# A change to a kernel

A Trainium2 kernel in raw Bass. Each change is traced through the code before it is run; then its result is given, and at the end why.

## The inputs

From the reference program:

~~~python
D_MODEL = 1024
BATCH = 1
SEQ = 512
DEPTH = 4
N_MIXERS = 3
EXPAND = 2
D_INNER = EXPAND * D_MODEL
CONF_KERNEL = 31
SHORT_KERNEL = 3
FOX_HEADS = 16
FOX_HEAD_DIM = D_INNER // FOX_HEADS
Q_BLOCK = 128
NORM_EPS = 1e-6
N_A = (DEPTH + 2) // 3
N_B = (DEPTH + 1) // 3
N_C = DEPTH // 3
DEPTH_2 = 1
HEAD_DIM = 64
N_HEADS_A = 8
N_IDX_HEADS = 8
IDX_DIM = 32
TOPK_TOKENS = 256
N_HEADS_B = 8
N_KV_GROUPS_B = 2
HEADS_PER_GROUP = N_HEADS_B // N_KV_GROUPS_B
CMP_BLOCK = 32
CMP_STRIDE = 16
CMP_HIDDEN = 128
SLC_BLOCK = 64
N_SLC_BLOCKS = 16
WINDOW = 512
FORCED_SCORE = 1.0e4
N_BUCKETS = 32
MAX_DISTANCE = 128
D_FF = 4 * D_MODEL
Q_BLOCK_A = 128
Q_BLOCK_B = 64
EPS = 1e-6
W_QA = N_HEADS_A * HEAD_DIM
W_KA = HEAD_DIM
W_VA = HEAD_DIM
W_QI = N_IDX_HEADS * IDX_DIM
W_KI = IDX_DIM
W_WI = N_IDX_HEADS
W_QB = N_HEADS_B * HEAD_DIM
W_KVB = 6 * N_KV_GROUPS_B * HEAD_DIM
W_GB = 3 * N_HEADS_B
W_GATE = 2 * D_MODEL
_drawn_inputs = setup_inputs
def setup_inputs(seed=0):
    out = dict(first_inputs(seed))
    for name, value in second_inputs(seed + 1).items():
        if name != "x":
            out[name + "_2"] = value
    return out
def setup_inputs(seed=0):
    import zlib
    import numpy as np
    out = dict(_drawn_inputs(seed))
    spreads = {}
    factors = {'a_conv_b': 3.935,
     'a_ln_b': 7.112,
     'b_q_norm': 3.692,
     'b_k_norm': 4.119,
     'norm_mix_2': 5.909,
     'cmp_pe_k_2': 8.0,
     'cmp_pe_v_2': 4.081,
     'norm_mlp_2': 3.504,
     'norm_final_2': 2.719}
    for name, (base, spread) in spreads.items():
        noise = np.random.default_rng([zlib.crc32(name.encode()), seed]).standard_normal(out[name].shape)
        drawn = base * np.exp(spread * noise) if base else spread * noise
        out[name] = __import__('jax').numpy.asarray(drawn.astype(out[name].dtype))
    for name, factor in factors.items():
        out[name] = (out[name] * factor).astype(out[name].dtype)
    return out
~~~

## The kernel

This version passes the check below. Parts that the changes do not touch are left out, as marked.

~~~python
from contextlib import ExitStack
import numpy as np
import concourse.bass as bass
from concourse import mybir
ALU = mybir.AluOpType
ACT = mybir.ActivationFunctionType
F32 = mybir.dt.float32
F32R = mybir.dt.float32r
P = 128
T = 512
NB = T // P
D = 1024
KD = D // P
E = 2048
KE = E // P
EPS = 1e-6
# ... lines 17 to 23 stand in the diff
def flat(waits):
    for w in waits:
        if w is None:
            continue
        if isinstance(w, list):
            yield from flat(w)
        else:
            yield w
class Queue:
    def __init__(self, sem):
        self.sem, self.n, self.ops, self.seen = sem, 0, [], {}
    def wait(self, *waits):
        for sem, value in flat(waits):
            if self.seen.get(sem, 0) < value:
                self.seen[sem] = value
                self.ops.append((None, sem, value))
    def do(self, fn, *waits):
        self.wait(*waits)
        self.n += 1
        self.ops.append((fn, self.sem, 1))
        return (self.sem, self.n)
# ... lines 45 to 47 left out
    def dma(self, out, in_, line, *waits):
        self.wait(*waits)
        line.n += 16
        self.ops.append((lambda e: e.dma_start(out, in_), line.sem, 16))
        return (line.sem, line.n)
    def play(self, eng):
        for fn, sem, value in self.ops:
            if fn is None:
                eng.wait_ge(sem, value)
            elif sem is None:
# ... lines 58 to 60 left out
class Line:
    def __init__(self, sem):
        self.sem, self.n = sem, 0
class Bank:
    def __init__(self, t):
        self.t, self.free = t, []
# ... lines 67 to 70 left out
def build_program(nc, x, a_norm, a_w_in, a_conv_w, a_conv_b, a_ln_g, a_ln_b, a_w_out, b_norm,
# ... lines 72 to 75 left out
    with ctx:
        def sb(name, cols, dt=F32):
            return ctx.enter_context(nc.sbuf_tensor(name, [P, cols], dt))
# ... lines 79 to 82 left out
        X = sb("X", KD * T)
        WR = sb("WR", 2 * 2048)
        HH = sb("HH", 8 * T, F32R)
        HL = sb("HL", 8 * T, F32R)
        WH = sb("WH", 2 * 2048, F32R)
        WL = sb("WL", 2 * 2048, F32R)
        identr = sb("identr", P, F32R)
        causr = sb("causr", P, F32R)
# ... lines 91 to 96 stand in the diff
        SM = sb("SM", 512)
        HT = sb("HT", 2 * T)
        SQ = sb("SQ", 2 * T)
        DG = sb("DG", 2 * T)
        AR = sb("AR", 21500)
        banks = [Bank(ctx.enter_context(nc.psum_tensor(f"ps{i}", [P, T], F32))) for i in range(8)]
# ... lines 103 to 109 left out
        def t3(ap, a):
            return ap.rearrange("p (a b) -> p a b", a=a)
        def xs(k):
            return X[:, k * T:(k + 1) * T]
        def ar(o, n=T):
            return AR[:, o:o + n]
        small_at = [0]
        def small(n):
            if small_at[0] + n > 512:
                small_at[0] = 0
            o = small_at[0]
            small_at[0] += n
            return SM[:, o:o + n]
        def mms(group, *waits):
            pe.wait(*waits)
            for n, (o, l, r, st, sp_) in enumerate(group):
                fn = lambda e, o=o, l=l, r=r, st=st, sp_=sp_: e.matmul(
                    o, l, r, start=st, stop=sp_, skip_group_check=True)
                if n == len(group) - 1:
                    return pe.do(fn)
                pe.quiet(fn)
        def transposes(group, *waits):
            pe.wait(*waits)
            for n, (o, i, idn) in enumerate(group):
                fn = lambda e, o=o, i=i, idn=idn: e.transpose(o, i, idn)
                if n == len(group) - 1:
                    return pe.do(fn)
                pe.quiet(fn)
        def activ(o, i, f, *waits, **kw):
            return act.do(lambda e: e.activation(o, i, f, **kw), *waits)
        def copy_a(o, i, *waits, **kw):
            return activ(o, i, ACT.Copy, *waits, **kw)
        def tt(q, o, a, b, op, *waits):
            return q.do(lambda e: e.tensor_tensor(o, a, b, op), *waits)
        def ts(q, o, a, s1, s2, op0, op1, *waits):
            if op1 is None:
                return q.do(lambda e: e.tensor_scalar(o, a, s1, None, op0), *waits)
            return q.do(lambda e: e.tensor_scalar(o, a, s1, s2, op0, op1), *waits)
        def stt(o, a, s, b, op0, op1, *waits):
            return dve.do(lambda e: e.scalar_tensor_tensor(o, a, s, b, op0, op1), *waits)
        def copy_v(o, i, *waits):
            return dve.do(lambda e: e.tensor_copy(o, i), *waits)
        def copy_p(o, i, *waits):
            return pool.do(lambda e: e.tensor_copy(o, i), *waits)
        specs = []
        def cols(w, *runs):
            specs.append(("in", w, runs))
        def rows(w, k0):
# ... lines 158 to 163 stand in the diff
            for i in range(KE // 2):
                cols(a_w_in[j], (2 * E + 256 * i, 256))
            for k in range(0, KE, 2):
                rows(a_w_out[j], k)
        layer_a_chunks(0)
        cols(b_w_in[0], (4 * E, 16))
# ... lines 170 to 177 stand in the diff
        for i in range(KE):
            cols(c_w_in[0], (2 * E + i * P, P), (i * P, P))
            cols(c_w_in[0], (E + i * P, P), (3 * E + i * P, P))
        for k in range(0, KE, 2):
            rows(c_w_out[0], k)
        layer_a_chunks(1)
        w2in = w_in[0]
        KV = 1448
        cols(w2in, (KV, 256))
        cols(w2in, (640, 256))
        cols(w2in, (512, 64), (512, 64), (896, 32), (896, 32), (896, 32), (896, 32))
        cols(w2in, (KV + 384, 128), (576, 64), (928, 8))
# ... lines 190 to 202 left out
        for i in range(16):
            cols(w_mlp_in[0], (256 * i, 256))
# ... lines 205 to 208 left out
        def halves(kind, tile, i, width):
            t = tile[:, (i % 2) * 2048:(i % 2 + 1) * 2048]
            if kind == "in":
                t = t.rearrange("p (k c) -> p k c", k=8)
                if width <= 128:
                    return [t[:, :, 0:width]]
                return [t[:, :, 0:128], t[:, :, 128:width]]
# ... lines 216 to 221 stand in the diff
                return
            kind, w, what = specs[i]
            c = chunks[i] = Chunk()
            slot = WR[:, (i % 2) * 2048:(i % 2 + 1) * 2048]
            before = chunks[i - 2].taken if i >= 2 else []
            c.width = 256
            if kind == "in":
                dst = slot.rearrange("p (k c) -> p k c", k=8)
                src = w.rearrange("(k p) n -> p k n", p=P)
                o = 0
                for c0, n in what:
                    c.landed = sp.dma(dst[:, :, o:o + n], src[:, :, c0:c0 + n], l_w[i % 2], before)
                    o += n
                c.width = o
            elif kind == "out":
# ... lines 237 to 243 stand in the diff
                return
            c, kind = chunks[i], specs[i][0]
            last = chunks[i - 2].used if i >= 2 else []
            raw = halves(kind, WR, i, c.width)
            c.hi, c.lo = halves(kind, WH, i, c.width), halves(kind, WL, i, c.width)
            c.ready = []
            for r, h, l in zip(raw, c.hi, c.lo):
                a = copy_a(h, r, c.landed, last)
                b = tt(pool, l, r, h, ALU.subtract, a, last)
                c.ready.append([a, b])
            c.taken = [a, b]
            load(i + 2)
        def next_chunk():
            i = at[0]
            at[0] += 1
            if i == 0:
                split(0)
            split(i + 1)
            return chunks[i]
        ready_h = [None] * 8
        def hs(tile, k, sl=slice(0, T)):
            return tile[:, k * T + sl.start:k * T + sl.stop]
        def gemm(c, half, o, *waits):
            group = []
            for k in range(8):
                for n, (w, h) in enumerate(((c.hi, HH), (c.hi, HL), (c.lo, HH))):
                    group.append((o, w[half][:, k, :], hs(h, k), k == 0 and n == 0, k == 7 and n == 2))
            pe.wait(c.ready[half], *waits)
            for k in range(8):
                last = mms(group[3 * k:3 * k + 3], ready_h[k])
            return last
        def gemm_tokens(c, half, tb, o, *waits):
            group = []
            sl = slice(tb * P, (tb + 1) * P)
            for k in range(8):
                for n, (h, w) in enumerate(((HH, c.hi), (HL, c.hi), (HH, c.lo))):
                    group.append((o, hs(h, k, sl), w[half][:, k, :], k == 0 and n == 0, k == 7 and n == 2))
            return mms(group, c.ready[half], ready_h, *waits)
        def rsqrt_small(src, n, scale, use_ln, *waits):
            v, s, y, a, b, c, r = (small(n) for _ in range(7))
            t0 = ts(dve, v, src, scale, EPS, ALU.mult, ALU.add, *waits)
            if use_ln:
                t1 = activ(s, v, ACT.Ln, t0)
                t2 = activ(y, s, ACT.Exp, t1, scale=-0.5)
            else:
                t1 = activ(s, v, ACT.Sqrt, t0)
                t2 = dve.do(lambda e: e.reciprocal(y, s), t1)
            t3_ = tt(dve, a, y, v, ALU.mult, t2)
            t4 = tt(dve, b, a, y, ALU.mult, t3_)
            t5 = ts(dve, c, b, -0.5, 1.5, ALU.mult, ALU.add, t4)
            return r, tt(dve, r, y, c, ALU.mult, t5), t0
        sq_free = [None, None]
        dg_free = [None, None]
        counts = {"sq": 0, "dg": 0, "ht": 0}
        ht_free = [None, None]
        def sq_slot():
            i = counts["sq"] % 2
            counts["sq"] += 1
            return i, SQ[:, i * T:(i + 1) * T]
# ... lines 303 to 316 stand in the diff
        def mean_square(bank):
            for k in range(KD):
                i, sq = sq_slot()
                a = activ(sq, xs(k), ACT.Square, x_ready[k], sq_free[i])
                sq_free[i] = t = column_sums(bank[:, 0:NB], sq, k == 0, k == KD - 1, a, bank.free)
            return rsqrt_small(bank[:, 0:NB], NB, 1.0 / D, False, t)
        def normalise(g):
# ... lines 324 to 330 stand in the diff
                ht = HT[:, i * T:(i + 1) * T]
                m = stt(ht, xs(k), g[:, k:k + 1], bc[:, :], ALU.mult, ALU.mult, b, ht_free[i], x_ready[k])
                a = copy_a(hs(HH, k), ht, m, h_free[0])
                l = tt(dve if k % 2 == 0 else pool, hs(HL, k), ht, hs(HH, k), ALU.subtract, a, m, h_free[0])
                ht_free[i] = [a, l]
                ready_h[k] = [a, l]
            bc.free = [m]
        def project(nk, tile):
            slot_free = [h_free[0]] * 8
            c = None
            for k in range(nk):
                src, made = tile(k)
# ... lines 343 to 347 left out
                for n in range(8):
                    sl = slice(n * P, (n + 1) * P)
                    b = banks[n]
                    t = mms([(b[:, :], c.hi[k % 2][:, sl], hs(HH, s), k == 0, False),
                             (b[:, :], c.hi[k % 2][:, sl], hs(HL, s), False, False),
                             (b[:, :], c.lo[k % 2][:, sl], hs(HH, s), False, k == nk - 1)],
                            c.ready[k % 2], a, l, b.free if k == 0 else None)
                    if k == nk - 1:
                        x_ready[n] = tt(dve, xs(n), xs(n), b[:, :], ALU.add, t)
                        b.free = [x_ready[n]]
                slot_free[s] = t
                c.used = t
# ... lines 360 to 371 stand in the diff
        xin = ar(0, NB * D)
        sA, sB = ar(4096, P), ar(4224, P)
        sC = ar(4352, 8 * P)
        va = {}
        o = 0
# ... lines 377 to 417 left out
        b.free = [v2]
        for j in range(2):
# ... lines 420 to 422 left out
            v3 = copy_v(CW[:, j * 496:(j + 1) * 496], b[:, 0:496], t)
            b.free = [v3]
        vecs = [v1, v2, v3]
        b1, b2 = banks[4], banks[6]
# ... lines 427 to 429 left out
        t1 = copy_v(gd[0:16, 0:T], b1[0:16, :], t)
        t2 = copy_v(gd[0:16, T:NDIST], b2[0:16, 0:P], t)
        b1.free, b2.free = [t1], [t2]
        scratch = nc.dram_tensor("bias_by_distance", (16, NDIST), F32).ap()
        bias_out = pool.dma(scratch, gd[0:16, :], l_b, t2)
        pool.wait(bias_out)
        VQ = sb("VQ", 1)
        bq_t = ts(dve, VQ[:, :], va["q_norm"], P ** -0.5, None, ALU.mult, None, v1)
        def layer_a(j):
            normalise(va["a_norm"][:, 8 * j:8 * j + 8])
            U = [ar(i * UW, UW) for i in range(KE)]
            Z = [ar(KE * UW + i * T) for i in range(KE)]
# ... lines 442 to 478 stand in the diff
                        c0 = stt(b[:, :], tap(k), w(k, i), b[:, :], ALU.mult, ALU.add, c0, pads)
                        yield
# ... lines 481 to 498 stand in the diff
                        next(work[0])
# ... lines 500 to 518 stand in the diff
                for half in range(2):
                    n = 2 * i + half
                    b = banks[n % 4]
# ... lines 522 to 553 stand in the diff
        LP = {}
        lp_free = {}
        def softmax_rows(key, logits, bias, n, at_, made, bank):
            p = LP["tiles"][at_][:, 0:n]
            neg = small(1)
            t = dve.do(lambda e: e.tensor_tensor_reduce(p, logits, bias, -1.0, 3e38, ALU.add, ALU.min, neg),
                       made, lp_free.get(at_))
            bank.free = [t]
            ssum = LP["sums"][key]
            return p, activ(p, p, ACT.Exp, t, scale=-1.0, bias=neg, accum_out=ssum)
        def layer_b():
            normalise(va["b_norm"])
            o = 0
            def take(n):
                nonlocal o
# ... lines 569 to 577 stand in the diff
            KN = [take(T) for _ in range(2)]
            CB = [take(T) for _ in range(2)]
            NEGC = take(T)
            SELH = take(2 * P)
            LF = take(64)
            FB = take(16)
            tri = RAW[0]
            fb = pool.dma(FB, bass.AP(b_f_bias.tensor, 0, [[0, P], [1, 16]]), l_b2, h_free[0])
            g = pool.do(lambda e: e.memset(tri, 1.0), h_free[0])
            tri_ready = pool.do(lambda e: e.affine_select(out=tri[:, 0:P], in_=tri[:, 0:P], compare_op=ALU.is_ge,
                                                          fill=0.0, base=0, pattern=[[1, P]],
                                                          channel_multiplier=-1), g)
            c = next_chunk()
            b = banks[5]
            for tb in range(NB):
                t = gemm_tokens(c, 0, tb, b[:, tb * 16:(tb + 1) * 16], b.free)
            c.used = t
            f, ab, ex, mn = take(64), take(64), take(64), take(64)
            for tb in range(NB):
                t1 = tt(dve, f[:, tb * 16:(tb + 1) * 16], b[:, tb * 16:(tb + 1) * 16], FB, ALU.add, t, fb)
            b.free = [t1]
            t2 = activ(ab, f, ACT.Abs, t1)
            t2 = activ(ex, ab, ACT.Exp, t2, scale=-1.0)
# ... lines 601 to 612 stand in the diff
                for half in range(2):
                    n = 2 * i + half
                    b = banks[n % 4]
                    t = gemm(c, half, b[:, :], b.free)
# ... lines 617 to 653 stand in the diff
                for half, (s, sq, made) in enumerate(st.sq):
# ... lines 655 to 681 stand in the diff
                st.sums = small(4)
                LP["sums"] = [st.sums[:, i:i + 1] for i in range(4)]
                st.p = []
                for i in range(NB):
                    n = (i + 1) * P
                    b = banks[4 + i % 2]
                    t = mms([(b[:, 0:n], QN[s][:, i * P:(i + 1) * P], KN[s][:, 0:n], True, False),
                             (b[:, i * P:n], identr[:, :], causr[:, :], False, True)], st.q, st.k, consts, b.free)
                    st.p.append(softmax_rows(i, b[:, 0:n], CB[s][:, 0:n], n, i, [t, st.cb], b))
                qn_free[s] = kn_free[s] = t
                cb_free[s] = b.free
                st.rinv = small(4)
# ... lines 694 to 748 stand in the diff
            project(KE, lambda i: (Z[i], z_ready[i]))
        def layer_c():
            normalise(va["c_norm"])
            Y = [ar(i * T) for i in range(KE)]
            o = KE * T
            cs = [ar(o + i * T) for i in range(2)]
            zs = [ar(o + (2 + i) * T) for i in range(2)]
            cu = [ar(o + 4 * T + i * (T + 2), T + 2) for i in range(2)]
            pads = [pool.do(lambda e, i=i: e.memset(cu[i][:, 0:2], 0.0), h_free[0]) for i in range(2)]
            w = lambda k, i: va["c_conv"][:, k * 16 + i:k * 16 + i + 1]
            done = [None] * KE
            for i in range(KE):
# ... lines 761 to 763 left out
                b0, b1, b2, b3 = banks[4 * s:4 * s + 4]
                t0 = gemm(c, 0, b0[:, :], b0.free)
# ... lines 766 to 783 left out
        def second():
            normalise(va["norm_mix"])
            o = 0
            def take(n):
                nonlocal o
                o += n
                return ar(o - n, n)
# ... lines 791 to 812 left out
            base = o
            PT = take(1280)
            LP["tiles"] = [take((i % 4 + 1) * P) for i in range(8)]
# ... lines 816 to 825 left out
            off = [0, 128, 384, 768]
            done1 = [h_free[0], x_ready]
            def table_load(h0, *waits):
                src = bass.AP(scratch.tensor, h0 * NDIST, [[1, P], [NDIST, 8], [1, T]])
                return pool.dma(t3(B, 8), src, l_b, bias_out, *waits)
            b_ready = table_load(8, done1)
            def hidden_in(w1, pe_, ln, *waits):
                src = w1[0].rearrange("(l d) n -> d l n", d=64)
                w3 = W1.rearrange("p (l n) -> p l n", l=32)
                pool.dma(w3[0:64, :, :], src, ln, *waits)
# ... lines 836 to 842 left out
            t0 = gemm(c, 0, banks[0][:, :], banks[0].free)
# ... lines 844 to 850 left out
            def compress(src, src_ready, w_ready, dst):
# ... lines 852 to 865 left out
                for g in range(2):
                    sl = slice(64 * g, 64 * g + 64)
# ... lines 868 to 914 left out
            bv = b[:, 0:288].rearrange("p (b c) -> p b c", b=NB)
# ... lines 916 to 968 left out
            def pump(n):
                while n > 0 and work:
                    try:
                        next(work[0])
                        n -= 1
                    except StopIteration:
                        work.pop(0)
# ... lines 976 to 1080 left out
                def turn(i):
                    n = (i + 1) * P
                    b = banks[6 + i % 2]
                    t = transposes([(b[:, k * P:(k + 1) * P], u.p[i][0][:, k * P:(k + 1) * P], ident[:, :])
                                    for k in range(i + 1)], u.pn[i], b.free)
                    lp_free[u.at + i] = t
                    e = copy_a(PT[:, off[i]:off[i] + n], b[:, 0:n], t, pt_free[0])
                    b.free = [e]
                    ev.append(e)
                def pv(i):
                    ot = u.o[u.row:u.row + 64, i * P:(i + 1) * P]
                    group = []
                    if u.compressed:
                        r = 32 * (u.h % 4)
                        g = u.h // 4
                        group.append((ot, CV[r:r + 32, g * 64:(g + 1) * 64],
                                      PCT[r:r + 32, g * T + i * P:g * T + (i + 1) * P], i == 0, False))
                    for k in range(i + 1):
                        group.append((ot, u.v(k), PT[:, off[i] + k * P:off[i] + (k + 1) * P],
                                      u.first and i == 0 and k == 0 and not u.compressed, k == i))
                    return mms(group, ev[i], u.v_ready, cv, pct_ready, u.o.free if u.first else None)
# ... lines 1102 to 1268 left out
def kernel(**inputs):
# ... lines 1270 to 1273 left out
    for name in _INS:
        a = np.ascontiguousarray(inputs[name])
        arrays[f"in_{name}"] = a
        args.append(nc.dram_tensor(f"in_{name}", a.shape, mybir.dt.from_np(a.dtype), kind="ExternalInput").ap())
    onehot = np.zeros((33, NDIST), np.float32)
    ends = BUCKET_AT[1:] + [NDIST]
    for n, (first, end) in enumerate(zip(BUCKET_AT, ends)):
# ... lines 1281 to 1283 left out
    args.append(nc.dram_tensor("in_onehot", onehot.shape, mybir.dt.float32, kind="ExternalInput").ap())
    args.append(nc.dram_tensor("out_y", (1, T, D), mybir.dt.float32, kind="ExternalOutput").ap())
# ... lines 1286 to 1288 left out
~~~

## The check

Each version is built for the chip and then run in the instruction-level simulator with its race detector on. The run must end, and the outputs must be finite and agree with the reference within bounds. A version can fail by a data race, a semaphore race, a deadlock, NaN or inf, wrong values, a read of memory that it has not written, or a refusal by the build. The simulator fills memory that was never written with NaN and refuses most reads of bytes that still belong to an earlier tile. The race detector takes semaphore waits and drains, with what follows from them, as order. Queue order serves between TensorE's matmuls and transposes, except in the row-tile case below; on another engine it does not order a compute instruction's write after an earlier compute instruction's read, whatever the distance. It also counts as data races, when nothing orders them, two engines on one PSUM bank and 32-partition quadrant, reads included; two matmuls from different row tiles of one tiling mode into one bank and quadrant; and two Pool instructions in which different Q7 cores both read or both write the same 16 partitions, the cores being counted from each operand's start partition. A wait on an engine's compute instruction covers its earlier compute instructions. Most reads of SBUF or PSUM bytes last written under another tensor's name are refused, padding included.

## Change 1, to the kernel above

~~~diff
--- before.py
+++ after.py
@@ -17,7 +17,7 @@
 NEG = -1e30
 TAPS = 31
 PAD = TAPS - 1
-POOL_TAPS = 4
+POOL_TAPS = 6
 UW = T + PAD
 BUCKET_AT = list(range(17)) + [19, 21, 24, 27, 31, 35, 40, 46, 52, 59, 67, 77, 87, 99, 113]
 NDIST = T + P
@@ -91,6 +91,8 @@
         MR = sb("MR", 1280, F32R)
         ident = sb("ident", P)
         ones = sb("ones", P)
+        centre = sb("centre", P)
+        ST = sb("ST", 208)
         VA = sb("VA", 112)
         VB = sb("VB", 96)
         CW = sb("CW", 2 * 496)
@@ -158,6 +160,8 @@
             specs.append(("out", w, k0))
         def wide(w, c0):
             specs.append(("wide", w, c0))
+        def deep(w, c0, k0):
+            specs.append(("deep", w, (c0, k0)))
         def layer_a_chunks(j):
             for i in range(KE):
                 cols(a_w_in[j], (i * P, P), (E + i * P, P))
@@ -170,8 +174,9 @@
         for i in range(KE // 2):
             cols(b_w_in[0], (3 * E + 256 * i, 256))
         for h in range(16):
-            if h % 2 == 0:
-                cols(b_w_in[0], (2 * E + h * P, 256))
+            if h % 4 == 0:
+                deep(b_w_in[0], 2 * E + h * P, 0)
+                deep(b_w_in[0], 2 * E + h * P, 4)
             cols(b_w_in[0], (h * P, P), (E + h * P, P))
         for k in range(0, KE, 2):
             rows(b_w_out[0], k)
@@ -216,6 +221,8 @@
             t = t.rearrange("p (k c) -> p k c", k=2 if kind == "out" else 4)
             if kind == "out":
                 return [t[:, 0, :], t[:, 1, :]]
+            if kind == "deep":
+                return [t[:, 0:2, :], t[:, 2:4, :]]
             return [t[:, :, 0:256], t[:, :, 256:512]]
         def load(i):
             if i >= len(specs):
@@ -237,7 +244,8 @@
                 src = w.rearrange("(k p) n -> p k n", p=P)[:, what:what + 2, :]
                 c.landed = sp.dma(slot.rearrange("p (k c) -> p k c", k=2), src, l_w[i % 2], before)
             else:
-                src = w.rearrange("(k p) n -> p k n", p=P)[:, :, what:what + 512]
+                c0, k0 = what if kind == "deep" else (what, 0)
+                src = w.rearrange("(k p) n -> p k n", p=P)[:, k0:k0 + 4, c0:c0 + 512]
                 c.landed = sp.dma(slot.rearrange("p (k c) -> p k c", k=4), src, l_w[i % 2], before)
         def split(i):
             if i >= len(specs):
@@ -303,14 +311,16 @@
         def column_sums(o, tile, first, last, *waits):
             return mms([(o[:, tb:tb + 1], tile[:, tb * P:(tb + 1) * P], ones[:, 0:1], first and tb == 0, last)
                         for tb in range(NB)], *waits)
-        def spread(col, o, ready, *waits):
+        def diagonal(col, ready):
             i = counts["dg"] % 2
             counts["dg"] += 1
             dg = DG[:, i * T:(i + 1) * T]
-            for tb in range(NB):
-                t = ts(dve, dg[:, tb * P:(tb + 1) * P], ident[:, :], col[:, tb:tb + 1], None, ALU.mult, None,
-                       ready, dg_free[i])
-            dg_free[i] = mms([(o, ones[:, :], dg, True, True)], t, *waits)
+            made = tt(dve, t3(dg, NB), ident[:, :].unsqueeze(1).broadcast_to([P, NB, P]),
+                      col.unsqueeze(2).broadcast_to([P, NB, P]), ALU.mult, ready, dg_free[i])
+            return i, dg, made
+        def spread(diag, o, *waits):
+            i, dg, made = diag
+            dg_free[i] = mms([(o, ones[:, :], dg, True, True)], made, *waits)
             return dg_free[i]
         x_ready = [None] * KD
         h_free = [None]
@@ -324,7 +334,7 @@
             st, bc = banks[6], banks[7]
             r, t, read = mean_square(st)
             st.free = [read]
-            b = spread(r, bc[:, :], t, bc.free)
+            b = spread(diagonal(r, t), bc[:, :], bc.free)
             for k in range(KD):
                 i = counts["ht"] % 2
                 counts["ht"] += 1
@@ -360,12 +370,15 @@
             h_free[0] = t
         g0 = pool.do(lambda e: e.memset(ident[:, :], 0.0))
         pool.do(lambda e: e.memset(ones[:, :], 1.0))
+        gc = pool.do(lambda e: e.memset(centre[:, :], -1.0 / P))
         SM0 = HT[:, 0:P]
         g0 = pool.do(lambda e: e.memset(SM0, 0.0))
         g1 = pool.do(lambda e: e.affine_select(out=ident[:, :], in_=ident[:, :], compare_op=ALU.not_equal, fill=1.0,
                                                base=0, pattern=[[-1, P]], channel_multiplier=1), g0)
         g2 = pool.do(lambda e: e.affine_select(out=SM0, in_=SM0, compare_op=ALU.is_ge, fill=NEG,
                                                base=0, pattern=[[-1, P]], channel_multiplier=1), g0)
+        pool.do(lambda e: e.affine_select(out=centre[:, :], in_=centre[:, :], compare_op=ALU.not_equal,
+                                          fill=1.0 - 1.0 / P, base=0, pattern=[[-1, P]], channel_multiplier=1), gc)
         g3 = copy_p(identr[:, :], ident[:, :], g1)
         consts = copy_p(causr[:, :], SM0, g2)
         ht_free[0] = consts
@@ -442,37 +455,54 @@
             o = KE * (UW + T)
             sig = [ar(o + i * T) for i in range(2)]
             acc1 = [ar(o + (2 + i) * T) for i in range(2)]
-            prod = [ar(o + (4 + i) * T) for i in range(2)]
-            pacc = ar(o + 6 * T)
+            prod = [ar(o + (4 + i) * T) for i in range(3)]
+            pacc = [ar(o + (7 + i) * T) for i in range(2)]
             w = lambda k, i: CW[:, j * 496 + k * 16 + i:j * 496 + k * 16 + i + 1]
             vec = lambda name, i: vb[name][:, 16 * j + i:16 * j + i + 1]
             pads = pool.do(lambda e: e.memset(AR[:, 0:KE * UW].rearrange("p (i u) -> p i u", i=KE)[:, :, 0:PAD], 0.0),
                            h_free[0], x_ready)
             sig_free = [None, None]
             acc1_free = [None, None]
-            state = {"pacc": None, "prod": [None, None], "np": 0, "sum": None}
+            pacc_free = [None, None]
+            prod_free = [None] * 3
+            n_prod = [0]
             conv_done = [None] * KE
             u_ready = [None] * KE
-            sums = banks[6]
+            sums, centred = banks[6], banks[7]
+            class Side:
+                def __init__(self, i):
+                    self.i, self.k, self.c0 = i, 0, None
+                def step(self):
+                    i = self.i
+                    u, b, pa = U[i], banks[4 + i % 2], pacc[i % 2]
+                    if self.k == 0:
+                        self.c0 = activ(b[:, :], u[:, PAD:], ACT.Identity, u_ready[i], vecs, b.free,
+                                        scale=w(PAD, i), bias=vec("conv_b", i))
+                        self.q = ts(pool, pa, u[:, 0:T], w(0, i), None, ALU.mult, None, u_ready[i], pads,
+                                    pacc_free[i % 2])
+                    elif self.k < POOL_TAPS:
+                        n = n_prod[0] % 3
+                        n_prod[0] += 1
+                        a = copy_a(prod[n], u[:, self.k:self.k + T], prod_free[n], pads, scale=w(self.k, i))
+                        prod_free[n] = self.q = tt(pool, pa, pa, prod[n], ALU.add, a, self.q)
+                    self.k += 1
+                def finish(self):
+                    while self.k < POOL_TAPS:
+                        self.step()
+            sides = {}
             def conv(i):
                 u = U[i]
                 tap = lambda k: u[:, k:k + T]
                 b = banks[4 + i % 2]
                 s1 = acc1[i % 2]
-                c0 = activ(b[:, :], tap(PAD), ACT.Identity, u_ready[i], vecs, b.free,
-                           scale=w(PAD, i), bias=vec("conv_b", i))
-                q = ts(pool, pacc, tap(0), w(0, i), None, ALU.mult, None, u_ready[i], pads, state["pacc"])
-                for k in range(1, POOL_TAPS):
-                    n = state["np"] % 2
-                    state["np"] += 1
-                    a = copy_a(prod[n], tap(k), state["prod"][n], pads, scale=w(k, i))
-                    q = tt(pool, pacc, pacc, prod[n], ALU.add, a, q)
-                    state["prod"][n] = q
-                yield
+                if i not in sides:
+                    sides[i] = Side(i)
+                sides[i].finish()
+                c0 = sides[i].c0
                 mid = (POOL_TAPS + PAD) // 2
                 ks0 = list(range(mid, PAD))
                 ks1 = list(range(POOL_TAPS, mid))
-                c1 = None
+                c1, n = None, 0
                 while ks0 or ks1:
                     if ks0:
                         k = ks0.pop(0)
@@ -481,18 +511,24 @@
                     if ks1:
                         k = ks1.pop(0)
                         if c1 is None:
-                            c1 = stt(s1, tap(k), w(k, i), pacc, ALU.mult, ALU.add, q, acc1_free[i % 2])
-                            state["pacc"] = c1
+                            c1 = stt(s1, tap(k), w(k, i), pacc[i % 2], ALU.mult, ALU.add, sides[i].q,
+                                     acc1_free[i % 2], pads)
+                            pacc_free[i % 2] = c1
                         else:
                             c1 = stt(s1, tap(k), w(k, i), s1, ALU.mult, ALU.add, c1)
                         yield
+                    n += 1
+                    if n > 1 and n % 2 == 0 and i + 1 < KE and u_ready[i + 1] is not None:
+                        if i + 1 not in sides:
+                            sides[i + 1] = Side(i + 1)
+                        sides[i + 1].step()
                 m = tt(dve, u[:, PAD:], b[:, :], s1, ALU.add, c0, c1)
                 b.free = [m]
                 acc1_free[i % 2] = m
                 conv_done[i] = m
-                state["sum"] = column_sums(sums[:, 0:NB], u[:, PAD:], i == 0, i == KE - 1, m, sums.free)
                 yield
             work = []
+            stats = {"n": 0, "last": None}
             def pump(n):
                 while n > 0 and work:
                     try:
@@ -500,19 +536,43 @@
                         n -= 1
                     except StopIteration:
                         work.pop(0)
+            def statistics(behind):
+                while stats["n"] < KE - behind and conv_done[min(stats["n"] + behind, KE - 1)] is not None:
+                    i = stats["n"]
+                    stats["n"] += 1
+                    u = U[i][:, PAD:]
+                    first = sums.free if i == 0 else None
+                    mms([(sums[:, 4 * i + tb:4 * i + tb + 1], u[:, tb * P:(tb + 1) * P], ones[:, 0:1],
+                          i == 0 and tb == 0, True) for tb in range(NB)], conv_done[i], first)
+                    t = mms([(centred[:, :], centre[:, :], u, True, True)], centred.free)
+                    s, sq = sq_slot()
+                    a = activ(sq, centred[:, :], ACT.Square, t, sq_free[s])
+                    centred.free = [a]
+                    if stats["last"] is not None:
+                        squares()
+                    stats["last"] = (i, s, sq, a)
+                if stats["n"] == KE and stats["last"] is not None:
+                    squares()
+            def squares():
+                i, s, sq, a = stats["last"]
+                stats["last"] = None
+                sq_free[s] = stats["sum"] = mms(
+                    [(sums[:, 64 + tb:65 + tb], sq[:, tb * P:(tb + 1) * P], ones[:, 0:1], False, i == KE - 1)
+                     for tb in range(NB)], a)
             for i in range(KE):
                 c = next_chunk()
                 bv, bg = banks[2 * (i % 2)], banks[2 * (i % 2) + 1]
-                tv = gemm(c, 0, bv[:, :], bv.free)
                 tg = gemm(c, 1, bg[:, :], bg.free)
-                c.used = tg
                 s = activ(sig[i % 2], bg[:, :], ACT.Sigmoid, tg, sig_free[i % 2])
                 bg.free = [s]
+                tv = gemm(c, 0, bv[:, :], bv.free)
+                c.used = tv
                 u_ready[i] = tt(dve, U[i][:, PAD:], bv[:, :], sig[i % 2], ALU.mult, tv, s)
                 bv.free = [u_ready[i]]
                 sig_free[i % 2] = u_ready[i]
+                statistics(2)
                 work.append(conv(i))
-                pump(17)
+                pump(16)
             z_ready = [None] * KE
             for i in range(KE // 2):
                 c = next_chunk()
@@ -522,32 +582,40 @@
                     t = gemm(c, half, b[:, :], b.free)
                     z_ready[n] = activ(Z[n], b[:, :], ACT.Silu, t)
                     b.free = [z_ready[n]]
+                    statistics(2)
                     pump(9)
                 c.used = t
             h_free[0] = t
             pump(10 ** 6)
-            mu, rs = small(NB), None
-            m = ts(dve, mu, sums[:, 0:NB], 1.0 / E, None, ALU.mult, None, state["sum"])
-            sums.free = [m]
-            bc = banks[7]
-            mb = spread(mu, bc[:, :], m, bc.free)
-            d_ready = [None] * KE
-            for i in range(KE):
-                u = U[i][:, PAD:]
-                d_ready[i] = tt(dve, u, u, bc[:, :], ALU.subtract, mb, state["sum"])
-                s, sq = sq_slot()
-                a = activ(sq, u, ACT.Square, d_ready[i], sq_free[s])
-                sq_free[s] = t = column_sums(sums[:, 0:NB], sq, i == 0, i == KE - 1, a, sums.free)
-            bc.free = [d_ready[KE - 1]]
-            r, t, read = rsqrt_small(sums[:, 0:NB], NB, 1.0 / E, False, t)
-            sums.free = [read]
-            t = spread(r, bc[:, :], t, bc.free)
-            rb = sig[0]
-            rb_ready = copy_a(rb, bc[:, :], t, sig_free[0])
-            bc.free = [rb_ready]
+            statistics(0)
+            mu = ST[:, 0:4]
+            dev, var, d2 = ST[:, 8:72], ST[:, 4:8], ST[:, 72:136]
+            mr = ST[:, 136:140]
+            own = ST[:, 140:204]
+            q = ts(dve, own, sums[:, 0:64], 1.0 / P, None, ALU.mult, None, stats["sum"])
+            q = dve.do(lambda e: e.tensor_reduce(mu, own.rearrange("p (i b) -> p b i", b=NB), mybir.AxisListType.X,
+                                                 ALU.add), q)
+            qm = ts(dve, mu, mu, 1.0 / KE, None, ALU.mult, None, q)
+            q = tt(dve, t3(dev, KE), t3(own, KE), mu.unsqueeze(1).broadcast_to([P, KE, NB]), ALU.subtract, qm)
+            q = tt(dve, d2, dev, dev, ALU.mult, q)
+            q = dve.do(lambda e: e.tensor_reduce(var, d2.rearrange("p (i b) -> p b i", b=NB), mybir.AxisListType.X,
+                                                 ALU.add), q)
+            q = stt(var, var, float(P), sums[:, 64:68], ALU.mult, ALU.add, q)
+            sums.free = [q]
+            r, t, read = rsqrt_small(var, NB, 1.0 / E, False, q)
+            b0, b1 = banks[0], banks[1]
+            q = tt(dve, mr, mu, r, ALU.mult, t, qm)
+            t0 = spread(diagonal(r, t), b0[:, :], b0.free)
+            t1 = spread(diagonal(mr, q), b1[:, :], b1.free)
+            rb, mb = sig[0], sig[1]
+            rb_ready = copy_a(rb, b0[:, :], t0, sig_free[0])
+            b0.free = [rb_ready]
+            mb_ready = copy_a(mb, b1[:, :], t1, sig_free[1])
+            b1.free = [mb_ready]
             def tile(i):
                 u = U[i][:, PAD:]
-                t = tt(dve, u, u, rb, ALU.mult, rb_ready, d_ready[i])
+                t = tt(dve, u, u, rb, ALU.mult, rb_ready, stats["sum"])
+                t = tt(dve, u, u, mb, ALU.subtract, mb_ready, t)
                 t = activ(u, u, ACT.Silu, t, scale=vec("ln_g", i), bias=vec("ln_b", i))
                 return u, tt(dve, u, u, Z[i], ALU.mult, t, z_ready[i])
             project(KE, tile)
@@ -569,9 +637,9 @@
                 o += n
                 return ar(o - n, n)
             Z = [take(T) for _ in range(KE)]
-            V = [take(NB * 256) for _ in range(2)]
+            V = [take(NB * T) for _ in range(2)]
             PT = [take(1280) for _ in range(2)]
-            LP["tiles"] = [take(T) for _ in range(5)]
+            LP["tiles"] = [take((i + 1) * P) for i in range(NB)]
             lp_free.clear()
             RAW = [take(T) for _ in range(2)]
             QN = [take(T) for _ in range(2)]
@@ -601,12 +669,7 @@
             t2 = activ(ab, ex, ACT.Ln, t2, bias=1.0)
             t3_ = ts(dve, mn, f, 0.0, None, ALU.min, None, t1)
             t4 = tt(dve, LF, mn, ab, ALU.subtract, t2, t3_)
-            b = banks[6]
-            t = mms([(b[0:16, tb * P:T], LF[:, tb * 16:(tb + 1) * 16], tri[:, 0:T - tb * P], tb == 0, tb == NB - 1)
-                     for tb in range(NB)], t4, tri_ready, b.free)
-            negc = copy_a(NEGC[0:16, :], b[0:16, :], t, scale=-1.0)
-            b.free = [negc]
-            raw_free = [t, None]
+            raw_free = [None, None]
             z_ready = [None] * KE
             for i in range(KE // 2):
                 c = next_chunk()
@@ -617,37 +680,52 @@
                     z_ready[n] = activ(Z[n], b[:, :], ACT.Silu, t)
                     b.free = [z_ready[n]]
                 c.used = t
+                if i == 1:
+                    b = banks[6]
+                    t = mms([(b[0:16, tb * P:T], LF[:, tb * 16:(tb + 1) * 16], tri[:, 0:T - tb * P],
+                              tb == 0, tb == NB - 1) for tb in range(NB)], t4, tri_ready, b.free)
+                    negc = copy_a(NEGC[0:16, :], b[0:16, :], t, scale=-1.0)
+                    b.free = [negc]
+                    raw_free[0] = t
             v_ready, v_free = [None, None], [None, None]
             qn_free, kn_free = [None, None], [None, None]
             cb_free, sel_free = [None, None], [None, None]
             pt_free = [None, None]
             heads = {}
             def values(h):
-                c = next_chunk()
-                s = (h // 2) % 2
-                v3 = V[s].rearrange("p (b c) -> p b c", b=NB)
-                done = []
-                for half in range(2):
-                    b = banks[half]
+                s = (h // 4) % 2
+                for part_ in range(2):
+                    c = next_chunk()
                     for tb in range(NB):
-                        t = gemm_tokens(c, half, tb, b[:, tb * P:(tb + 1) * P], b.free)
-                    e = copy_a(v3[:, :, half * P:(half + 1) * P], b[:, :].rearrange("p (b c) -> p b c", b=NB),
-                               t, v_free[s])
-                    b.free = [e]
-                    done.append(e)
-                c.used = t
-                v_ready[s] = done
+                        b = banks[tb]
+                        sl = slice(tb * P, (tb + 1) * P)
+                        group = []
+                        for kk in range(4):
+                            k = 4 * part_ + kk
+                            wh, wl = c.hi[kk // 2][:, kk % 2, :], c.lo[kk // 2][:, kk % 2, :]
+                            for n, (x_, w_) in enumerate(((HH, wh), (HH, wl), (HL, wh))):
+                                group.append((b[:, :], hs(x_, k, sl), w_, k == 0 and n == 0, k == 7 and n == 2))
+                        t = mms(group, c.ready, ready_h, b.free)
+                        if part_ == 1:
+                            e = (copy_v if tb % 2 else copy_a)(V[s][:, tb * T:(tb + 1) * T], b[:, :], t, v_free[s])
+                            b.free = [e]
+                            done = v_ready[s] if tb else []
+                            v_ready[s] = done + [e]
+                    c.used = t
             def part(h, half):
                 st = heads[h]
                 b = banks[half]
                 t = gemm(st.c, half, b[:, :], b.free)
                 st.c.used = t
-                a = copy_a(RAW[half], b[:, :], t, raw_free[half])
                 s, sq = sq_slot()
                 a2 = activ(sq, b[:, :], ACT.Square, t, sq_free[s])
                 b.free = [a2]
-                st.raw.append(a)
                 st.sq.append((s, sq, a2))
+            def keep(h, half):
+                b = banks[half]
+                a = copy_a(RAW[half], b[:, :], b.free, raw_free[half])
+                b.free = [a]
+                heads[h].raw.append(a)
             def statistics(h):
                 st = heads[h]
                 b = banks[2]
@@ -655,27 +733,30 @@
                     t = mms([(b[:, half * 4 + tb:half * 4 + tb + 1], sq[:, tb * P:(tb + 1) * P], ones[:, 0:1],
                               half == 0 and tb == 0, True) for tb in range(NB)], made, b.free)
                     sq_free[s] = t
-                st.rs, st.rs_ready, read = rsqrt_small(b[:, 0:8], 8, 1.0 / P, True, t)
+                rs, t, read = rsqrt_small(b[:, 0:8], 8, 1.0 / P, True, t)
                 b.free = [read]
+                st.dq = diagonal(rs[:, 0:4], t)
+                st.dk = diagonal(rs[:, 4:8], t)
+                sel = SELH[0:16, (h % 2) * P:(h % 2 + 1) * P]
+                st.sel = copy_v(sel, ident[0:16, h:h + 1].broadcast_to([16, P]), sel_free[h % 2])
             def normal(h):
                 st = heads[h]
                 s = h % 2
+                b = banks[3]
+                sel = SELH[0:16, s * P:(s + 1) * P]
+                sel_free[s] = t = mms([(b[:, :], sel, NEGC[0:16, :], True, True)], st.sel, negc, b.free)
+                st.cb = copy_a(CB[s], b[:, :], t, cb_free[s])
+                b.free = [st.cb]
                 b = banks[2]
-                t = spread(st.rs[:, 0:4], b[:, :], st.rs_ready, b.free)
+                t = spread(st.dq, b[:, :], b.free)
                 st.q = stt(QN[s], RAW[0], VQ[:, 0:1], b[:, :], ALU.mult, ALU.mult, t, st.raw[0], bq_t, qn_free[s])
                 b.free = [st.q]
                 raw_free[0] = st.q
                 b = banks[7]
-                t = spread(st.rs[:, 4:8], b[:, :], st.rs_ready, b.free)
+                t = spread(st.dk, b[:, :], b.free)
                 st.k = stt(KN[s], RAW[1], va["k_norm"], b[:, :], ALU.mult, ALU.mult, t, st.raw[1], kn_free[s])
                 b.free = [st.k]
                 raw_free[1] = st.k
-                sel = SELH[0:16, s * P:(s + 1) * P]
-                se = copy_v(sel, ident[0:16, h:h + 1].broadcast_to([16, P]), sel_free[s])
-                b = banks[2]
-                sel_free[s] = t = mms([(b[:, :], sel, NEGC[0:16, :], True, True)], se, negc, b.free)
-                st.cb = copy_a(CB[s], b[:, :], t, cb_free[s])
-                b.free = [st.cb]
             def scores(h):
                 st = heads[h]
                 s = h % 2
@@ -694,55 +775,59 @@
                 r = dve.do(lambda e: e.reciprocal(st.rinv, st.sums), [x[1] for x in st.p])
                 st.pn = [ts(pool, p, p, st.rinv[:, i:i + 1], None, ALU.mult, None, r)
                          for i, (p, _) in enumerate(st.p)]
-            def weigh(h):
+            off = [0, 128, 384, 768]
+            def turn(h, i):
                 st = heads[h]
-                s, vs_ = h % 2, (h // 2) % 2
-                v3 = V[vs_].rearrange("p (b c) -> p b c", b=NB)
+                s = h % 2
+                n = (i + 1) * P
+                b = banks[6 + i % 2]
+                t = transposes([(b[:, k * P:(k + 1) * P], st.p[i][0][:, k * P:(k + 1) * P], ident[:, :])
+                                for k in range(i + 1)], st.pn[i], b.free)
+                lp_free[i] = t
+                dst = PT[s][:, off[i]:off[i] + n]
+                e = (copy_v if i % 2 else copy_a)(dst, b[:, 0:n], t, pt_free[s])
+                b.free = [e]
+                st.ev.append(e)
+            def weigh(h, i):
+                st = heads[h]
+                s, vs_ = h % 2, (h // 4) % 2
                 ob = banks[3]
-                ev = []
-                off = [0, 128, 384, 768]
-                def turn(i):
-                    n = (i + 1) * P
-                    b = banks[6 + i % 2]
-                    t = transposes([(b[:, k * P:(k + 1) * P], st.p[i][0][:, k * P:(k + 1) * P], ident[:, :])
-                                    for k in range(i + 1)], st.pn[i], b.free)
-                    lp_free[i] = t
-                    dst = PT[s][:, off[i]:off[i] + n]
-                    e = (copy_v if i % 2 else copy_a)(dst, b[:, 0:n], t, pt_free[s])
-                    b.free = [e]
-                    ev.append(e)
-                def pv(i):
-                    return mms([(ob[:, i * P:(i + 1) * P], v3[:, k, (h % 2) * P:(h % 2 + 1) * P],
-                                 PT[s][:, off[i] + k * P:off[i] + (k + 1) * P], i == 0 and k == 0, k == i)
-                                for k in range(i + 1)], ev[i], v_ready[vs_], ob.free)
-                turn(0)
-                turn(1)
-                pv(0)
-                turn(2)
-                pv(1)
-                turn(3)
-                pv(2)
-                t = pv(3)
-                pt_free[s] = v_free[vs_] = t
-                z_ready[h] = tt(dve, Z[h], ob[:, :], Z[h], ALU.mult, t, z_ready[h])
-                ob.free = [z_ready[h]]
+                o_ = (h % 4) * P
+                t = mms([(ob[:, i * P:(i + 1) * P], V[vs_][:, k * T + o_:k * T + o_ + P],
+                          PT[s][:, off[i] + k * P:off[i] + (k + 1) * P], i == 0 and k == 0, k == i)
+                         for k in range(i + 1)], st.ev[i], v_ready[vs_], ob.free)
+                if i == 3:
+                    pt_free[s] = v_free[vs_] = t
+                    z_ready[h] = tt(dve, Z[h], ob[:, :], Z[h], ALU.mult, t, z_ready[h])
+                    ob.free = [z_ready[h]]
             for h in range(18):
                 if h < 16:
-                    if h % 2 == 0:
+                    if h % 4 == 0:
                         values(h)
                     st = heads[h] = Chunk()
-                    st.raw, st.sq = [], []
+                    st.raw, st.sq, st.ev = [], [], []
                     st.c = next_chunk()
+                    part(h, 0)
                 if 1 <= h <= 16:
                     normal(h - 1)
                 if h < 16:
-                    part(h, 0)
+                    keep(h, 0)
                 if h >= 2:
-                    weigh(h - 2)
+                    turn(h - 2, 0)
+                    turn(h - 2, 1)
                 if h < 16:
                     part(h, 1)
+                    keep(h, 1)
+                if h >= 2:
+                    turn(h - 2, 2)
+                    weigh(h - 2, 0)
+                    turn(h - 2, 3)
+                    weigh(h - 2, 1)
+                    weigh(h - 2, 2)
                 if 1 <= h <= 16:
                     scores(h - 1)
+                if h >= 2:
+                    weigh(h - 2, 3)
                 if h < 16:
                     statistics(h)
             h_free[0] = heads[15].c.used
~~~

### Trace

1. The hunks in order.
 - `POOL_TAPS` 4 to 6.
 - New SBUF `centre` (128 columns) and `ST` (208).
 - New chunk kind `deep`, in specs, `halves` and `load`.
 - `spread` split into `diagonal` (DVE, DG slot) and `spread` (PE); `normalise` follows.
 - `centre` is built on Pool.
 - Layer A: three `prod`, two `pacc`, a `Side` class that prefetches convolution work, statistics in banks 6 and 7 during the loops, a new variance through `ST`, spreads in banks 0 and 1.
 - Layer B: wider `V`, four `LP` tiles, the `negc` block moved into the gate loop, `values` for four heads in banks 0 to 3, `part` split with `keep`, `sel` and the diagonals made earlier, `cb` in bank 3, `weigh` split by block.

2. Space. Printed tensors in columns: six of 4096 give 24576; identr and causr 256; MR 1280; ident and ones 256; centre 128; ST 208; VA 112; VB 96; CW 992; SM 512; HT, SQ and DG 3072; AR 21500; VQ 1. The total is 52989 columns, 211956 bytes. The Trainium skill's SBUF page gives 224 KiB less 16 KiB of scratch, about 208 KiB, so about 900 bytes remain. Lines 79 to 82 and 103 to 109 are left out; no other `sb` call is printed. AR in layer A: 16·(542+512) = 16864, `prod` ends at 20448, `pacc` at 21472. Layer B: Z 8192, V 12288, PT 14848, LP 16128, RAW 17152, QN 18176, KN 19200, CB 20224, NEGC 20736, SELH 20992, LF 21056, FB 21072, four scratch 21328. Both stay under 21500.

3. `deep`. The slot is 4·512 = 2048 columns; `halves` returns [P,2,512] twice. `c.hi[kk // 2][:, kk % 2, :]` for kk 0..3 picks rows k0+kk. With k = 4·part_+kk, start is at k=0, n=0 and stop at k=7, n=2. Specs push two deeps and then q/k for h%4==0; the loop consumes two in `values` and then `st.c`. Does `split` see `used` in time? The part 1 `next_chunk` splits A+2 after A's `c.used = t`; `st.c` splits B+2 after B's. The order matches.

4. `centre`. The memset writes -1/128; the select waits `gc` and puts 1-1/128 on the diagonal, a symmetric I - J/128. Does PE read it before it is made? The mms have no direct wait on it, but PE has waited `ready_h`, whose odd k come from later Pool instructions, and a wait covers earlier ones.

5. `diagonal`. ident broadcast over blocks times col over the columns gives the same diagonal blocks as four tensor_scalars. It waits `ready` and `dg_free[i]`. In layer B `st.dq` and `st.dk` take both slots in `statistics(h)`; `normal(h)` spreads both before `statistics(h+1)` makes more. Is a slot overwritten before its spread? No other diagonal is printed between them. The callers of `spread` that are printed have the new signature.

6. `Side`, i=0: `finish` runs k=0..5: c0 into bank 4, pacc[0], prods 0,1,2,0,1. Each prod write waits `prod_free[n]`; each Pool add waits `a` and its predecessor. The first write of prod waits `pads`, which waits `h_free`. mid = 18; ks0 is 18..29, ks1 6..17, twelve loops, steps at n=2,4,...,12: six, exactly k=0..5 of i+1. Could Side(1) write bank 5 under an open reader? For i+1 with i of 1 or more, the bank's last user is conv(i-1), which finished before conv(i) began, so `b.free` holds its `m`; `pacc_free` holds its c1. For Side(1) no convolution has used them yet: `b.free` holds the reader from before the loop and `pacc_free[1]` is None. The taps in the bank read pad columns: the unchanged stt waits `c0, pads`, and the new c1 waits `pads` as well.

7. `m` overwrites u. Are Pool's tap 0 and ACT's copies finished? c1 waited `sides[i].q`, the last Pool add, behind each copy; c0 covers ACT's read of u; the DVE chains are waited through c0 and c1. That closes the write-after-read.

8. Statistics. The pump does 16·16+32·9... two halves in eight chunks give 16·9 = 144, so 256+144 = 400 = 16·25 yields. Trips: i=0 emits once conv_done[2] exists; a middle i=7 needs conv_done[9]; `statistics(0)` flushes 14 and 15 and the last squares. Slots alternate: stat 2 reuses slot 0 after squares(0) set `sq_free[0]`. Bank 7: PE writes after `centred.free`, ACT reads. Only PE touches bank 6 until the end. Bits: start occurs once, at i=0, tb=0, with M=128, clearing the whole bank in four quadrants. Columns 0..63 are written once each; 64..67 overwrite first and then accumulate. The Trainium skill's PSUM page describes exactly this idiom of one `first_mm` with disjoint columns.

9. Variance. own = chunk sums/128, mu = their mean over 16, d2 = squared deviations, var = 128·Σd2 + Σ centred squares, scaled by 1/2048. This is the exact decomposition. Each DVE step waits its predecessor; `own` waits `stats["sum"]`, the last PE squares, so both sums reads are ordered. `mr` waits `t, qm`. Each ST range is written before it is read; 204 of 208 columns are used. The stt has one PSUM input. u·r - mu·r is the wanted value; `tile` waits `stats["sum"]` before overwriting u. sig[1] waits `sig_free[1]`.

10. The `negc` move. tri sits in RAW[0]; `raw_free[0] = t` is set at i==1, before any `keep`. Bank 6 is otherwise idle in that loop. The overwritten `t` and `b` are not used afterwards.

11. Layer B loop, h=4: `values(4)` waits `b.free` of banks 0..3. Bank 2's readers ended at `read`, bank 3's at z_ready of head 1. V slot 1 is new; at h=8 slot 0 was last read by head 3, weighed at h=5. `keep(h,0)` comes after `normal(h-1)`, which set `raw_free[0]`. Does cb in bank 3 meet the output? `normal` writes and frees it by ACT; `weigh(h-2, 0)` waits that free; `z_ready` frees it before the next cb. scores(h-1) reuses the single LP set: all four turns of h-2 were emitted earlier and set `lp_free`. PT slot h%2 is held until weigh 3, and the next head uses the other. At h=16 and 17 only the tails run.

12. Deadlock: every wait names an instruction already emitted, so no cycle is formed. `sel` waits `sel_free`, set two heads earlier.

13. Nothing found fails. The riskiest access is Side(i+1)'s early write to bank and pacc, closed by `b.free` and `pacc_free[i % 2]`; the thin SBUF margin and the left-out lines are the remainder. The forecast is a pass.

Verdict before the run: it passes the check (chance of passing: 83 in 100).

### Result

The version passed the check.

## Why change 1 passed

A near version failed with a data race:

~~~text
RaceCondition: Single-core race (core 0)
READ(AR) without proper synchronization with prior op WRITE(AR) which is Activation instruction #355, but this READ is only synchronized with Activation instructions through #352.
Prior Instruction I-19434 : ACT Activation wait:S[s_pe]>=759 out=[dt.float32@AR_set+16128:[[21500, 128], [1, 512]]] in=[dt.float32@ps0_set:[[512, 128], [1, 512]], 0, 1, 0] func=ActivationFunctionType.Copy  update:S[s_act]++1
[cut]
~~~

From that version to this one:

~~~diff
--- before.py
+++ after.py
@@ -718,10 +718,13 @@
                 t = gemm(st.c, half, b[:, :], b.free)
                 st.c.used = t
-                a = copy_a(RAW[half], b[:, :], t, raw_free[half])
                 s, sq = sq_slot()
                 a2 = activ(sq, b[:, :], ACT.Square, t, sq_free[s])
                 b.free = [a2]
-                st.raw.append(a)
                 st.sq.append((s, sq, a2))
+            def keep(h, half):
+                b = banks[half]
+                a = copy_a(RAW[half], b[:, :], b.free, raw_free[half])
+                b.free = [a]
+                heads[h].raw.append(a)
             def statistics(h):
                 st = heads[h]
@@ -808,4 +811,6 @@
                 if 1 <= h <= 16:
                     normal(h - 1)
+                if h < 16:
+                    keep(h, 0)
                 if h >= 2:
                     turn(h - 2, 0)
@@ -813,4 +818,5 @@
                 if h < 16:
                     part(h, 1)
+                    keep(h, 1)
                 if h >= 2:
                     turn(h - 2, 2)
~~~

The place most easily broken is the single `RAW[0]` buffer, shared by consecutive heads. `normal(h - 1)` reads it in `st.q = stt(QN[s], RAW[0], ...)`, so head h's copy must be issued after that read and wait for it. In this version `keep(h, 0)` follows `normal(h - 1)`, which has set `raw_free[0] = st.q`; `copy_a(RAW[half], b[:, :], b.free, raw_free[half])` waits on it.

The near version copied inside `part(h, 0)`, which already ran before `normal(h - 1)`, so the wait was on an older `raw_free[0]`. The message fits: `AR_set+16128` is where `RAW` starts in layer B, the source is `ps0_set`, the function `Copy`. The reader is not named; likely it is head 0's `st.q`. Its vector chain would then be ordered through the `Exp` of `statistics(0)` as #352, with two split copies before head 1's copy, #355. The rule, from the check, is that only waits or drains order the two. Waiting alone would not have helped, since the read would then meet head 1's data; that value error was not run.

`RAW[1]` stays safe because `part(h, 1)` and `keep(h, 1)` both follow `normal(h - 1)`. Bank 0 holds head h's product meanwhile: `normal` uses banks 2, 3 and 7.

On a chip. No chip run of this version is shown, and a pass in the simulator leaves that open.

The trace in hindsight. Step 11 decided it: "`keep(h,0)` comes after `normal(h-1)`, which set `raw_free[0]`". Step 13 ranked `Side` as riskier, while the near version broke on `RAW[0]`.

Step 6 is false in "six, exactly k=0..5 of i+1" for the first two chunks. `u_ready[i + 1]` is still None when `conv(0)` passes n=2, 4 and 6 and when `conv(1)` passes n=2, so they prefetch three and five steps. `finish` emits the rest, and the order stays sound.

Step 8 is false in "`statistics(0)` flushes 14 and 15". At the last `statistics(2)` call 391 yields have been pumped, and `conv_done[15]` is set only on the way to the 400th, so chunk 13 is flushed too: 13, 14 and 15. The order stays sound.

Step 2's margin of about 900 bytes rested on left-out lines; the build accepted the space, so that doubt is settled.

To carry over. When a pipelined loop moves a stage ahead of the previous item's reader, check each single-buffered tile that stage writes: the write must be issued after the reader that sets its free token, or it waits on an older one.
